# Two-layer transformer trunk: biased attention, gated convolution FFN, layer norm

A Trainium2 kernel in Tile, and a series of changes to it. Each change is traced through the code, then its result is given.

The kernel streams all weights as 724 halves of 128 x 1024 fp32; ScalarE and VectorE split each half into a rounded part `wh` and a remainder `wl`, four of each in flight, and TensorE sums three products of the parts in PSUM. Each half consumed is one slot: `take` splits ahead and emits the `before` entries due, the half's matmuls follow, and `step` emits the `behind` entries and advances the slot. The stages of one attention head are filed over five such slots, so that ScalarE and VectorE work lies between the projection matmuls. `project_out` adds the sums from PSUM to the scaled residual, gathers statistics, normalizes, and turns the result back into `xT` for the next block. Tile derives the semaphores from the tiles that each instruction reads and writes, in the order in which the code emits them.

## The inputs

The reference program's inputs, by name, type and shape:

~~~text
x: float32 [1, 256, 2048]
rel_bias: float32 [32, 16]
moba_w_qkv: float32 [1, 2048, 6144]
moba_w_o: float32 [1, 2048, 2048]
swa_w_kv: float32 [2048, 1024]
swa_w_q: float32 [1, 2048, 2048]
swa_sinks: float32 [1, 16]
swa_w_o: float32 [1, 2048, 2048]
ffn_w_up: float32 [2, 2048, 11008]
ffn_conv_w: float32 [2, 3, 11008]
ffn_conv_b: float32 [2, 11008]
ffn_w_down: float32 [2, 5504, 2048]
ln_g: float32 [2, 2, 2048]
ln_b: float32 [2, 2, 2048]
~~~

## The kernel

This version passes the check below.

~~~python
import math
from contextlib import ExitStack
import numpy as np
import concourse.bass as bass
import concourse.tile as tile
from concourse import mybir
from concourse.masks import make_identity
from concourse._compat import with_exitstack
F32 = mybir.dt.float32
F32R = mybir.dt.float32r
AF = mybir.ActivationFunctionType
ALU = mybir.AluOpType
AX = mybir.AxisListType
P = 128
T = 256
D = 2048
KB = D // P
NH = 16
KVH = 4
GRP = NH // KVH
DFF = 5504
FT = DFF // P
NCH = D // 512
NBUCKET = 32
MAXD = 128
WINDOW = 128
ALPHA = math.sqrt(2.0)
EPS = 1e-5
NEG = -1e30
SCALE = P ** -0.5
UL = 384
RAW_BUFS = 4
HALF_BUFS = 4
AHEAD = HALF_BUFS - 1
HW = 1024
@with_exitstack
def trunk(ctx: ExitStack, tc: tile.TileContext, wst, xT_in, x_in, relb, onehot, umask, sinks, conv_in, ln_g, ln_b, out):
    nc = tc.nc
    ctx.enter_context(tc.manual_schedule())
    const = ctx.enter_context(tc.tile_pool(name="const", bufs=1))
    wpool = ctx.enter_context(tc.tile_pool(name="wpool", bufs=RAW_BUFS))
    spool = ctx.enter_context(tc.tile_pool(name="spool", bufs=HALF_BUFS))
    psum = ctx.enter_context(tc.tile_pool(name="psum", bufs=4, space=bass.MemoryType.PSUM))
    dram = ctx.enter_context(tc.tile_pool(name="dram", bufs=1, space=bass.MemoryType.DRAM))
    stat = ctx.enter_context(tc.tile_pool(name="stat", bufs=4))
    gbp = ctx.enter_context(tc.tile_pool(name="gbp", bufs=1))
    n_halves = wst.shape[0]
    raws, halves = {}, {}
    todo = {"load": 0, "split": 0}
    def load_weights():
        u = todo["load"]
        if u < n_halves:
            raws[u] = wpool.tile([P, HW], F32, name="raw")
            nc.sync.dma_start(raws[u], wst[u])
            todo["load"] += 1
    def split_upto(i):
        while todo["split"] <= min(i, n_halves - 1):
            s = todo["split"]
            r = raws.pop(s)
            wh = spool.tile([P, HW], F32R, name="wh")
            wl = spool.tile([P, HW], F32R, name="wl")
            nc.scalar.activation(wh, r, AF.Copy)
            nc.vector.tensor_tensor(out=wl, in0=r, in1=wh.bitcast(F32), op=ALU.subtract)
            halves[s] = (wh, wl)
            todo["split"] += 1
            load_weights()
    slot = {"now": 0}
    before, behind = {}, {}
    def at(n, f, *a):
        before.setdefault(slot["now"] + n, []).append((f, a))
    def pe_at(n, f, *a):
        behind.setdefault(slot["now"] + n, []).append((f, a))
    def run(agenda):
        for n in sorted(n for n in agenda if n <= slot["now"]):
            for f, a in agenda.pop(n):
                f(*a)
    def step():
        run(behind)
        slot["now"] += 1
    nexth = {"i": 0}
    def take(ahead=AHEAD):
        i = nexth["i"]
        nexth["i"] += 1
        split_upto(i + ahead)
        run(before)
        return halves.pop(i)
    xT = const.tile([P, KB, 2 * T], F32R, name="xT")
    res = const.tile([P, 2, D], F32, name="res")
    with tc.tile_pool(name="x0", bufs=1) as x0p:
        xc = x0p.tile([P, KB, T], F32, name="xc")
        for k0, k1 in ((0, 2), (2, 4), (4, 8), (8, 12), (12, 16)):
            nc.sync.dma_start(xc[:, k0:k1], xT_in[:, k0:k1, :])
            if todo["load"] < RAW_BUFS:
                load_weights()
            nc.scalar.activation(xT[:, k0:k1, 0:T], xc[:, k0:k1], AF.Copy)
            nc.vector.tensor_tensor(out=xT[:, k0:k1, T:2 * T], in0=xc[:, k0:k1],
                                    in1=xT[:, k0:k1, 0:T].bitcast(F32), op=ALU.subtract)
            if k0 < 8:
                split_upto(todo["split"])
    def load_residual():
        for t in range(2):
            nc.gpsimd.dma_start(res[:, t, :], x_in[t * P:(t + 1) * P, :])
    at(24, load_residual)
    ident = const.tile([P, P], F32, name="ident")
    make_identity(nc, ident)
    eps = const.tile([P, 1], F32, name="eps")
    nc.vector.memset(eps, EPS)
    sk = const.tile([P, NH], F32, name="sk")
    nc.gpsimd.dma_start(sk, bass.AP(tensor=sinks.tensor, offset=sinks.offset, ap=[[0, P], [1, NH]]))
    nsk = const.tile([P, NH], F32, name="nsk")
    nc.vector.tensor_scalar(nsk, sk, -1.0, None, op0=ALU.mult)
    junk = const.tile([P, 1], F32, name="junk")
    ud = dram.tile([2, NH, UL], F32, name="ud")
    band = dram.tile([2, NH, P, 2 * P], F32, name="band")
    with tc.tile_pool(name="up", bufs=1) as up:
        rb = up.tile([NBUCKET, NH], F32, name="rb")
        nc.gpsimd.dma_start(rb, relb)
        oh = up.tile([NBUCKET, UL], F32, name="oh")
        nc.gpsimd.dma_start(oh, onehot)
        um = up.tile([NH, 2, UL], F32, name="um")
        nc.gpsimd.dma_start(um, umask)
        pu = psum.tile([P, 512], F32, name="at")
        nc.tensor.matmul(pu[:NH, :UL], rb, oh, start=True, stop=True)
        us = up.tile([NH, 2, UL], F32, name="us")
        for l in range(2):
            nc.vector.tensor_tensor(out=us[:, l], in0=pu[:NH, :UL], in1=um[:, l], op=ALU.add)
            nc.gpsimd.dma_start(ud[l], us[:, l])
    def spread_bias(l, h0, h1):
        a = ud[l, h0:h1, :]
        nc.gpsimd.dma_start(band[l, h0:h1], bass.AP(tensor=a.tensor, offset=a.offset + P - 1,
                                                    ap=[[UL, h1 - h0], [-1, P], [1, 2 * P]]))
    def load_bias(bias, l, h0, h1):
        nc.gpsimd.dma_start(bias[:, h0:h1, :], band[l, h0:h1].rearrange("h q j -> q h j"))
    def ws_unit(acc, ordered=True):
        def cols(w, j):
            return w[:, j * P:(j + 1) * P]
        o = acc[:, 0:T]
        if not ordered:
            pair = [take(AHEAD - i) for i in range(2)]
            for k in range(KB):
                wh, wl = pair[k // 8]
                nc.tensor.matmul(o, cols(wh, k % 8), xT[:, k, 0:T], start=(k == 0), stop=False)
                nc.tensor.matmul(o, cols(wl, k % 8), xT[:, k, 0:T], start=False, stop=False)
            for k in range(KB):
                nc.tensor.matmul(o, cols(pair[k // 8][0], k % 8), xT[:, k, T:2 * T], start=False, stop=(k == KB - 1))
            step()
            split_upto(nexth["i"])
            run(before)
            step()
            split_upto(nexth["i"] + 1)
            return
        for hf in range(2):
            wh, wl = take()
            for j in range(8):
                k = hf * 8 + j
                nc.tensor.matmul(acc, cols(wh, j), xT[:, k, :], start=(k == 0), stop=False)
                nc.tensor.matmul(o, cols(wl, j), xT[:, k, 0:T], start=False, stop=(k == KB - 1))
            step()
    class Moving:
        def __init__(self, src, nk):
            self.src, self.nk, self.half, self.pos = src, nk, None, 0
        def block(self, ahead=AHEAD):
            if self.pos % 2 == 0:
                self.half = take(ahead)
            j = self.pos % 2
            self.pos += 1
            return [w[:, j * 512:(j + 1) * 512] for w in self.half]
        def mm(self, acc, k, t, wh, wl):
            sh = self.src[:, k, t * P:(t + 1) * P]
            sl = self.src[:, k, T + t * P:T + (t + 1) * P]
            nc.tensor.matmul(acc, sh, wh, start=(k == 0), stop=False)
            nc.tensor.matmul(acc, sh, wl, start=False, stop=False)
            nc.tensor.matmul(acc, sl, wh, start=False, stop=(k == self.nk - 1))
        def tilewise(self, accs, k, n, done):
            blocks = [self.block(AHEAD - i // 2) for i in range(n)]
            for t in range(2):
                for i, (wh, wl) in enumerate(blocks):
                    self.mm(accs[t], k + i, t, wh, wl)
                    if t and i % 2:
                        step()
                        split_upto(nexth["i"] + i // 2)
                        run(before)
                done(t)
        def chunk(self, accs, early=None, late=None):
            k = 0
            if early:
                k = 2 * HALF_BUFS
                self.tilewise(accs, 0, k, early)
            last = min(2 * HALF_BUFS, self.nk) if late else 0
            if last:
                last -= (self.pos + self.nk - k - last) % 2
            while k < self.nk - last:
                wh, wl = self.block()
                for t in range(2):
                    self.mm(accs[t], k, t, wh, wl)
                k += 1
                if self.pos % 2 == 0:
                    step()
            if late:
                self.tilewise(accs, k, last, late)
    def acc_tile():
        return psum.tile([P, 512], F32, name="acc")
    def project_out(src, nk, li, after, preload):
        mv = Moving(src, nk)
        stats = stat.tile([P, 2, NCH, 6], F32, name="stats", bufs=1)
        gb = gbp.tile([P, 2, D], F32, name="gb")
        for i, a in enumerate((ln_g, ln_b)):
            nc.gpsimd.dma_start(gb[:, i], bass.AP(tensor=a.tensor, offset=a.offset + li * D, ap=[[0, P], [1, D]]))
        ag, rs = {}, {}
        def evac(n, t, acc):
            z = res[:, t, n * 512:(n + 1) * 512]
            nc.vector.scalar_tensor_tensor(z, z, ALPHA, acc, op0=ALU.mult, op1=ALU.add)
            nc.vector.bn_stats(stats[:, t, n, :], z)
        def moments(t):
            ag[t] = stat.tile([P, 2], F32, name="ag")
            nc.vector.bn_aggr(ag[t], stats[:, t, :, :])
            sd = stat.tile([P, 1], F32, name="sd")
            nc.scalar.activation(sd, ag[t][:, 1:2], AF.Sqrt, bias=eps, scale=1.0)
            if t:
                nc.scalar.activation(junk, eps, preload)
            rs[t] = stat.tile([P, 1], F32, name="rs")
            return sd
        def norm(t, c):
            cs = slice(c * 512, (c + 1) * 512)
            z = res[:, t, cs]
            nc.vector.scalar_tensor_tensor(z, z, ag[t][:, 0:1], gb[:, 0, cs], op0=ALU.subtract, op1=ALU.mult)
            nc.vector.scalar_tensor_tensor(z, z, rs[t], gb[:, 1, cs], op0=ALU.mult, op1=ALU.add)
            if not after:
                nc.sync.dma_start(out[t * P:(t + 1) * P, cs], z)
        def turn(t, c):
            pt = psum.tile([P, 512], F32, name="at")
            for j in range(4):
                k = 4 * c + j
                nc.tensor.transpose(pt[:, j * P:(j + 1) * P], res[:, t, k * P:(k + 1) * P], ident)
            nc.scalar.activation(xT[:, 4 * c:4 * c + 4, t * P:(t + 1) * P],
                                 pt.rearrange("p (a b) -> p a b", a=4), AF.Copy)
            return pt
        def low(t, c, pt):
            nc.vector.tensor_tensor(out=xT[:, 4 * c:4 * c + 4, T + t * P:T + (t + 1) * P],
                                    in0=pt.rearrange("p (a b) -> p a b", a=4),
                                    in1=xT[:, 4 * c:4 * c + 4, t * P:(t + 1) * P].bitcast(F32), op=ALU.subtract)
        def late(t):
            evac(NCH - 1, t, accs[t])
            if t == 0 or not after:
                sd = moments(t)
                nc.vector.reciprocal(rs[t], sd)
                for c in range(NCH):
                    norm(t, c)
                return
            pts = [turn(0, c) for c in range(2)]
            sd = moments(1)
            for c in range(2):
                low(0, c, pts[c])
            nc.vector.reciprocal(rs[1], sd)
            pts += [turn(0, c) for c in range(2, NCH)]
            norm(1, 0)
            low(0, 2, pts[2])
            norm(1, 1)
            low(0, 3, pts[3])
            norm(1, 2)
            norm(1, 3)
        for n in range(NCH):
            accs = [acc_tile(), acc_tile()]
            if n < NCH - 1:
                mv.chunk(accs)
                for t in range(2):
                    at(0, evac, n, t, accs[t])
            else:
                nc.scalar.activation(junk, eps, AF.Sqrt)
                mv.chunk(accs, late=late)
        def rest():
            pts = [turn(1, c) for c in range(NCH)]
            for c in range(NCH):
                low(1, c, pts[c])
        return rest
    def attention(pool, l, h, qT, vt, kT, bias, oT):
        at_tile = lambda: psum.tile([P, 512], F32, name="at")
        L = pool.tile([P, 3 * P], F32, name="L", bufs=3)
        PT = pool.tile([P, 3 * P], F32, name="PT", bufs=3)
        nm = stat.tile([P, 2], F32, name="nm")
        S = {}
        tiles = ((0, slice(0, P)), (1, slice(P, 3 * P)))
        def scores():
            S["ps"] = ps = at_tile()
            nc.tensor.matmul(ps[:, 0:P], qT[:, 0:P], kT[:, 0:P], start=True, stop=True)
            nc.tensor.matmul(ps[:, P:3 * P], qT[:, P:T], kT[:, 0:T], start=True, stop=True)
        def logits():
            for t, c in tiles:
                nc.vector.scalar_tensor_tensor(L[:, c], S["ps"][:, c], SCALE, bias[:, h, (1 - t) * P:2 * P],
                                               op0=ALU.mult, op1=ALU.add)
                nc.vector.reduce_max(nm[:, t:t + 1], L[:, c], axis=AX.X, negate=True)
            if l:
                nc.vector.tensor_scalar(nm, nm, nsk[:, h:h + 1], None, op0=ALU.min)
        def softmax():
            sm = stat.tile([P, 2], F32, name="sm")
            for t, c in tiles:
                nc.scalar.activation(L[:, c], L[:, c], AF.Exp, bias=nm[:, t:t + 1], scale=1.0, accum_out=sm[:, t:t + 1])
            if l:
                es = stat.tile([P, 2], F32, name="es")
                nc.scalar.activation(es, nm, AF.Exp, bias=sk[:, h:h + 1], scale=1.0)
                nc.vector.tensor_tensor(out=sm, in0=sm, in1=es, op=ALU.add)
            rs = stat.tile([P, 2], F32, name="rsm")
            nc.vector.reciprocal(rs, sm)
            for t, c in tiles:
                nc.vector.tensor_scalar(L[:, c], L[:, c], rs[:, t:t + 1], None, op0=ALU.mult)
        def transposes():
            S["pt"] = pt = at_tile()
            for j in range(3):
                nc.tensor.transpose(pt[:, j * P:(j + 1) * P], L[:, j * P:(j + 1) * P], ident)
        def probabilities():
            nc.scalar.activation(PT, S["pt"][:, 0:3 * P], AF.Copy)
        def values():
            S["po"] = po = at_tile()
            nc.tensor.matmul(po[:, 0:T], vt[:, 0, :], PT[:, 0:T], start=True, stop=False)
            nc.tensor.matmul(po[:, P:T], vt[:, 1, :], PT[:, T:T + P], start=False, stop=True)
        def outputs():
            po = S["po"]
            nc.scalar.activation(oT[:, h, 0:T], po[:, 0:T], AF.Copy)
            nc.vector.tensor_tensor(out=oT[:, h, T:2 * T], in0=po[:, 0:T], in1=oT[:, h, 0:T].bitcast(F32),
                                    op=ALU.subtract)
        pe_at(0, scores)
        at(1, logits)
        at(2, softmax)
        pe_at(2, transposes)
        at(3, probabilities)
        pe_at(3, values)
        at(4, outputs)
    def layer_attention(l, rest):
        with tc.tile_pool(name=f"att{l}", bufs=2) as pool:
            bias = pool.tile([P, NH, 2 * P], F32, name="bias", bufs=1)
            for i, h in enumerate(range(0, NH, 4)):
                at((8 - 4 * l) * i, spread_bias, l, h, h + 4)
                at((8 - 4 * l) * i, load_bias, bias, l, h, h + 4)
            oT = pool.tile([P, NH, 2 * T], F32R, name="oT", bufs=1)
            def v_group(early=None):
                mv = Moving(xT, KB)
                accs = [acc_tile(), acc_tile()]
                mv.chunk(accs, early=early)
                vt = pool.tile([P, 2, 512], F32, name="vt", bufs=1 if l else 2)
                def evac():
                    for t in range(2):
                        nc.scalar.activation(vt[:, t, :], accs[t], AF.Copy)
                at(0, evac)
                return vt
            def feat_unit(name, bufs):
                acc = acc_tile()
                ws_unit(acc)
                o = pool.tile([P, T], F32, name=name, bufs=bufs)
                def evac():
                    nc.scalar.activation(o, acc[:, T:2 * T], AF.Copy)
                    nc.vector.tensor_tensor(out=o, in0=acc[:, 0:T], in1=o, op=ALU.add)
                at(0, evac)
                return o
            if l == 0:
                for g in range(NH // 4):
                    vt = v_group()
                    for j in range(4):
                        h = 4 * g + j
                        q = feat_unit("qT", 4)
                        k = feat_unit("kT", 4)
                        attention(pool, l, h, q, vt[:, :, j * P:(j + 1) * P], k, bias, oT)
            else:
                vt = v_group(lambda t: rest() if t == 0 else None)
                ks = [feat_unit("kT", KVH) for _ in range(KVH)]
                for h in range(NH):
                    q = feat_unit("qT", 4)
                    j = h // GRP
                    attention(pool, l, h, q, vt[:, :, j * P:(j + 1) * P], ks[j], bias, oT)
            return project_out(oT, NH, 2 * l, True, AF.Gelu_apprx_tanh)
    def layer_ffn(l, rest):
        with tc.tile_pool(name=f"ffn{l}", bufs=2) as pool:
            aT = pool.tile([P, FT, 2 * T], F32R, name="aT", bufs=1)
            cw = pool.tile([P, FT, 2, 4], F32, name="cw", bufs=1)
            nc.gpsimd.dma_start(cw, conv_in[l])
            rest()
            def conv(i, s, acc, whole, c):
                w = cw[:, i, s, :]
                h = acc[:, 0:T]
                if not whole:
                    h = pool.tile([P, T], F32, name="h")
                    nc.scalar.activation(h, acc[:, T:2 * T], AF.Copy)
                    nc.vector.tensor_tensor(out=h, in0=acc[:, 0:T], in1=h, op=ALU.add)
                nc.vector.tensor_scalar(c, h, w[:, 2:3], w[:, 3:4], op0=ALU.mult, op1=ALU.add)
                nc.vector.scalar_tensor_tensor(c[:, 1:T], h[:, 0:T - 1], w[:, 1:2], c[:, 1:T], op0=ALU.mult, op1=ALU.add)
                nc.vector.scalar_tensor_tensor(c[:, 2:T], h[:, 0:T - 2], w[:, 0:1], c[:, 2:T], op0=ALU.mult, op1=ALU.add)
            def gate(i, g, v):
                nc.vector.tensor_tensor(out=g, in0=g, in1=v, op=ALU.mult)
            def store(i, g):
                nc.scalar.activation(aT[:, i, 0:T], g, AF.Copy)
                nc.vector.tensor_tensor(out=aT[:, i, T:2 * T], in0=g, in1=aT[:, i, 0:T].bitcast(F32), op=ALU.subtract)
            for i in range(FT):
                g, v = (pool.tile([P, T], F32, name=f"c{s}") for s in range(2))
                for s, c in enumerate((g, v)):
                    first = i == 0 and s == 0
                    acc = acc_tile()
                    ws_unit(acc, not first)
                    at(0, conv, i, s, acc, first, c)
                    if s == 0:
                        at(1, nc.scalar.activation, c, c, AF.Gelu_apprx_tanh)
                at(0, gate, i, g, v)
                at(1, store, i, g)
            return project_out(aT, FT, 2 * l + 1, l == 0, AF.Exp)
    rest = None
    for l in range(2):
        rest = layer_ffn(l, layer_attention(l, rest))
def _bucket(d):
    n = np.maximum(d, 0)
    me = NBUCKET // 2
    nf = np.maximum(n, 1).astype(np.float32)
    large = me + (np.log(nf / np.float32(me)) / np.float32(math.log(MAXD / me)) * np.float32(NBUCKET - me)).astype(np.int32)
    return np.where(n < me, n, np.minimum(large, NBUCKET - 1))
def _consts():
    d = 2 * P - 1 - np.arange(UL)
    onehot = (_bucket(d)[None, :] == np.arange(NBUCKET)[:, None]).astype(np.float32)
    m0 = np.where(d >= 0, 0.0, NEG).astype(np.float32)
    m1 = np.where((d >= 0) & (d < WINDOW), 0.0, NEG).astype(np.float32)
    return onehot, np.broadcast_to(np.stack([m0, m1]), (NH, 2, UL)).copy()
def _still(w):
    k, n = w.shape
    return w.reshape(2, k // P // 2, P, n // P, P).transpose(3, 0, 2, 1, 4).reshape(n // P, 2, P, HW)
def _moving(w):
    k, n = w.shape
    b = w.reshape(k // P, P, n // 512, 512).transpose(2, 0, 1, 3).reshape(-1, 2, P, 512)
    return b.transpose(0, 2, 1, 3).reshape(-1, P, HW)
def _stream(w_qkv, w_o0, w_kv, w_q, w_o1, w_up, w_down):
    parts = []
    q, k, v = (w_qkv[:, i * D:(i + 1) * D] for i in range(3))
    for g in range(4):
        c = slice(512 * g, 512 * (g + 1))
        parts.append(_moving(v[:, c]))
        parts.append(np.stack([_still(q[:, c]), _still(k[:, c])], 1).reshape(-1, P, HW))
    def ffn(l):
        up = w_up[l]
        parts.append(np.stack([_still(up[:, :DFF]), _still(up[:, DFF:])], 1).reshape(-1, P, HW))
        parts.append(_moving(w_down[l]))
    parts.append(_moving(w_o0))
    ffn(0)
    parts.append(_moving(w_kv[:, 512:]))
    parts.append(_still(w_kv[:, :512]).reshape(-1, P, HW))
    parts.append(_still(w_q).reshape(-1, P, HW))
    parts.append(_moving(w_o1))
    ffn(1)
    return np.concatenate(parts, 0)
def kernel(**inputs):
    import concourse.bacc as _bacc
    from concourse.bass_utils import run_bass_kernel_spmd as _run
    a = {k: np.asarray(v) for k, v in inputs.items()}
    x = a["x"].reshape(T, D)
    onehot, umask = _consts()
    cv = np.concatenate([a["ffn_conv_w"], a["ffn_conv_b"][:, None, :]], 1)
    cv = cv.reshape(2, 4, 2, FT, P).transpose(0, 4, 3, 2, 1)
    host = {
        "wst": _stream(a["moba_w_qkv"][0], a["moba_w_o"][0], a["swa_w_kv"], a["swa_w_q"][0], a["swa_w_o"][0],
                       a["ffn_w_up"], a["ffn_w_down"]),
        "xT": x.reshape(T, KB, P).transpose(2, 1, 0),
        "x": x,
        "rel_bias": a["rel_bias"],
        "onehot": onehot,
        "umask": umask,
        "sinks": a["swa_sinks"],
        "conv": cv,
        "ln_g": a["ln_g"].reshape(4, D),
        "ln_b": a["ln_b"].reshape(4, D),
    }
    nc = _bacc.Bacc("TRN2", target_bir_lowering=False, num_devices=1)
    arrays, ap = {}, {}
    for name, v in host.items():
        v = np.ascontiguousarray(v)
        arrays[f"in_{name}_dram"] = v
        ap[name] = nc.dram_tensor(f"in_{name}_dram", v.shape, mybir.dt.from_np(v.dtype), kind="ExternalInput").ap()
    o = nc.dram_tensor("out_0_dram", (T, D), F32, kind="ExternalOutput").ap()
    with tile.TileContext(nc) as tc:
        trunk(tc, ap["wst"], ap["xT"], ap["x"], ap["rel_bias"], ap["onehot"], ap["umask"], ap["sinks"], ap["conv"],
              ap["ln_g"], ap["ln_b"], o)
    r = _run(nc, [arrays], core_ids=[0])
    return r.results[0]["out_0_dram"].reshape(1, T, D)
~~~

## The check

Each version is built for the chip and then run in the instruction-level simulator with its race detector on. The run must end, and the outputs must be finite and agree with the reference within bounds. A version can fail by a data race (a PSUM bank conflict among them), a semaphore race, a deadlock, NaN or inf, wrong values, a read of memory that it has not written, or a refusal by the build. The simulator fills memory that was never written with NaN and refuses most reads of bytes that still belong to an earlier tile. Tile gives a tile its slot at its first write; tiles of one tag take their slots in the order in which the code first writes them, while other ready work may be reordered; a deadlock over slots is found when the kernel is built.

## Change 1, to the kernel above

~~~diff
--- before.py
+++ after.py
@@ -66,8 +66,9 @@
             load_weights()
     slot = {"now": 0}
     before, behind = {}, {}
-    def at(n, f, *a):
-        before.setdefault(slot["now"] + n, []).append((f, a))
+    def at(n, f, *a, first=False):
+        fs = before.setdefault(slot["now"] + n, [])
+        fs.insert(0 if first else len(fs), (f, a))
     def pe_at(n, f, *a):
         behind.setdefault(slot["now"] + n, []).append((f, a))
     def run(agenda):
@@ -349,7 +350,7 @@
                 def evac():
                     nc.scalar.activation(o, acc[:, T:2 * T], AF.Copy)
                     nc.vector.tensor_tensor(out=o, in0=acc[:, 0:T], in1=o, op=ALU.add)
-                at(0, evac)
+                at(0, evac, first=True)
                 return o
             if l == 0:
                 for g in range(NH // 4):
~~~

The change gives at a first flag that puts an entry at the head of its slot's list, and feat_unit uses it for its evac. Two things are to be checked: whether no entry that evac now overtakes has to precede it for a qT, kT or acc slot to come free, and whether scores is still emitted after the evac of both its operands.

`evac` of `feat_unit` reads `acc` and writes `o`. Let S be the slot in which a head calls `attention`. The entries that `evac` can overtake are `softmax` or `outputs` of earlier heads, the bias transfers and `load_residual`; none of them touches `qT`, `kT` or `acc`. A `qT` slot comes free through `scores` of the head four earlier, emitted at least 22 slots before in layer 0 and 8 in layer 1. `kT` in layer 0 has the same four buffers and a distance of 24 slots, and in layer 1 four tiles for four buffers. The `evac` of `v_group` runs at the first `take` of the next unit, two slots ahead of that unit's own `evac`.

`pe_at(0, scores)` files under S in `behind`, and the last operand's `evac` files under S in `before`. The `take` of slot S calls `run(before)`, a half's matmuls follow, and only then does `step()` call `run(behind)`. The other operand was copied in an earlier slot. The position inside the `before` list cannot place `evac` behind `scores`.

Verdict: it passes the check.

Result: the version passed the check.

## Change 2, on top of change 1

~~~diff
--- before.py
+++ after.py
@@ -113,19 +113,20 @@
     junk = const.tile([P, 1], F32, name="junk")
     ud = dram.tile([2, NH, UL], F32, name="ud")
     band = dram.tile([2, NH, P, 2 * P], F32, name="band")
-    with tc.tile_pool(name="up", bufs=1) as up:
-        rb = up.tile([NBUCKET, NH], F32, name="rb")
+    def bias_table(pool):
+        rb = pool.tile([NBUCKET, NH], F32, name="rb", bufs=1)
+        oh = pool.tile([NBUCKET, UL], F32, name="oh", bufs=1)
+        us = pool.tile([NH, 2, UL], F32, name="us", bufs=1)
         nc.gpsimd.dma_start(rb, relb)
-        oh = up.tile([NBUCKET, UL], F32, name="oh")
         nc.gpsimd.dma_start(oh, onehot)
-        um = up.tile([NH, 2, UL], F32, name="um")
-        nc.gpsimd.dma_start(um, umask)
-        pu = psum.tile([P, 512], F32, name="at")
-        nc.tensor.matmul(pu[:NH, :UL], rb, oh, start=True, stop=True)
-        us = up.tile([NH, 2, UL], F32, name="us")
-        for l in range(2):
-            nc.vector.tensor_tensor(out=us[:, l], in0=pu[:NH, :UL], in1=um[:, l], op=ALU.add)
-            nc.gpsimd.dma_start(ud[l], us[:, l])
+        nc.gpsimd.dma_start(us, umask)
+        def table():
+            pu = psum.tile([P, 512], F32, name="at")
+            nc.tensor.matmul(pu[:NH, :UL], rb, oh, start=True, stop=True)
+            for l in range(2):
+                nc.vector.tensor_tensor(out=us[:, l], in0=pu[:NH, :UL], in1=us[:, l], op=ALU.add)
+                nc.gpsimd.dma_start(ud[l], us[:, l])
+        pe_at(3, table)
     def spread_bias(l, h0, h1):
         a = ud[l, h0:h1, :]
         nc.gpsimd.dma_start(band[l, h0:h1], bass.AP(tensor=a.tensor, offset=a.offset + P - 1,
@@ -322,16 +323,18 @@
         pe_at(0, scores)
         at(1, logits)
         at(2, softmax)
-        pe_at(2, transposes)
-        at(3, probabilities)
-        pe_at(3, values)
-        at(4, outputs)
+        pe_at(3, transposes)
+        at(4, probabilities)
+        pe_at(4, values)
+        at(5, outputs)
     def layer_attention(l, rest):
         with tc.tile_pool(name=f"att{l}", bufs=2) as pool:
+            if l == 0:
+                bias_table(pool)
             bias = pool.tile([P, NH, 2 * P], F32, name="bias", bufs=1)
             for i, h in enumerate(range(0, NH, 4)):
-                at((8 - 4 * l) * i, spread_bias, l, h, h + 4)
-                at((8 - 4 * l) * i, load_bias, bias, l, h, h + 4)
+                at(4 + (8 - 4 * l) * i, spread_bias, l, h, h + 4)
+                at(4 + (8 - 4 * l) * i, load_bias, bias, l, h, h + 4)
             oT = pool.tile([P, NH, 2 * T], F32R, name="oT", bufs=1)
             def v_group(early=None):
                 mv = Moving(xT, KB)
~~~

The change builds the bias table inside the first attention pool at a later slot, adds the mask in place in us, and delays the bias transfers and the attention stages from transposes onward. Two things are to be checked: whether table writes ud before the first spread_bias reads it, and whether every head's outputs fills oT before project_out reads that head.

`bias_table(pool)` is called at slot 0, so `pe_at(3, table)` files under slot 3. Each half of the first V group is one slot, and the `step()` that ends slot 3 emits the matmul, the in-place adds and `nc.gpsimd.dma_start(ud[l], us[:, l])` for both layers. The first `spread_bias` is filed at 4 and is emitted by the `take` of slot 4, after those stores. The Trainium skill's page "DMA: Bandwidth & Descriptors" says that a shared queue does not order two DMAs; here Tile sees a write and then a read of `ud` and adds the wait. The add reads and writes the same elements of `us`, after the mask's load. Head 0's `logits` comes at slot 13.

Let S be the slot in which head 15 calls `attention`. Its `outputs` is filed at S+5. `project_out` starts at S with two blocks per half, so `k` = 14 and 15 are read in slot S+7. Layer 1 spaces heads two slots apart: head 14 is filled at S+3, and head 13 at S+1 for a read in S+6. Layer 0 spaces them four apart, so head 14 is filled at S+1. Every read follows its writer. `L`, now held until the `transposes` three slots after a head's call, has three buffers, so its buffer is next written seven slots after that call at the earliest; `vt` of layer 0's group g is last read at slot 24g+28 and its buffer is rewritten at 24g+56.

Verdict: it passes the check.

Result: the version passed the check.

## Change 3, to the kernel above

~~~diff
--- before.py
+++ after.py
@@ -321,10 +321,10 @@
         pe_at(0, scores)
         at(1, logits)
         at(2, softmax)
-        pe_at(2, transposes)
-        at(3, probabilities)
-        pe_at(3, values)
-        at(4, outputs)
+        pe_at(3, transposes)
+        at(4, probabilities)
+        pe_at(4, values)
+        at(5, outputs)
     def layer_attention(l, rest):
         with tc.tile_pool(name=f"att{l}", bufs=2) as pool:
             bias = pool.tile([P, NH, 2 * P], F32, name="bias", bufs=1)
~~~

The change runs transposes, probabilities, values and outputs of each attention head one slot later. Two things are to be checked: whether the buffers of L, PT, vt and the at tag suffice for the longer lives of their tiles, and whether outputs of the last heads is emitted before project_out reads their part of oT.

Let S be the slot in which a head calls `attention`. `L` is first written by `logits` at S+1 and last read by `transposes`, now at S+3. Layer 1 spaces heads two slots apart, so the head that reuses its buffer, three later, writes at S+7. `PT` is written and read in slot S+4. Each `at` tile is written behind one slot and read in the next one's `before`: `ps` at S and S+1, `pt` at S+3 and S+4, `po` at S+4 and S+5. Slot S+4 adds the `po` of this head and the `ps` of the head two later, two of four banks. In layer 0 `vt` of group g is last read at slot 24g+28, and its buffer is rewritten by group g+2 at 24g+56; layer 1 has one `vt` tile.

For head 15 `outputs` is now filed at S+5. `project_out` begins at S and reads two blocks of `oT` per slot, so head 15 is read in S+7. In layer 1 head 14 is filled at S+3 and read in S+7, and head 13 at S+1 and read in S+6. The `take` of a slot emits `outputs` ahead of that slot's matmuls, so each read follows its write.

Verdict: it passes the check.

Result: the version passed the check.

## Change 4, to the kernel above

~~~diff
--- before.py
+++ after.py
@@ -329,8 +329,8 @@
         with tc.tile_pool(name=f"att{l}", bufs=2) as pool:
             bias = pool.tile([P, NH, 2 * P], F32, name="bias", bufs=1)
             for i, h in enumerate(range(0, NH, 4)):
-                at((8 - 4 * l) * i, spread_bias, l, h, h + 4)
-                at((8 - 4 * l) * i, load_bias, bias, l, h, h + 4)
+                at(4 + (8 - 4 * l) * i, spread_bias, l, h, h + 4)
+                at(4 + (8 - 4 * l) * i, load_bias, bias, l, h, h + 4)
             oT = pool.tile([P, NH, 2 * T], F32R, name="oT", bufs=1)
             def v_group(early=None):
                 mv = Moving(xT, KB)
~~~

The change queues every spread_bias and load_bias four slots later in both layers. Two things are to be checked: whether each group of four heads has its part of bias loaded before logits of its first head in layer 0, and whether the same holds in layer 1, where the groups are four slots apart and heads follow every two slots.

In layer 0 the entries for group i are filed under slot 4 + 8i: 4, 12, 20 and 28. One group of heads costs 8 halves of V and 16 halves of Q and K, 24 slots. The first head of group i calls `attention` at slot 24i + 12, and `at(1, logits)` puts its read of `bias` at 24i + 13: 13, 37, 61 and 85. Each `load_bias` is emitted nine or more slots ahead of its reader, and `spread_bias` stands just ahead of it in the same list. Tile orders the two transfers through `band`, and `ud` is written at the start of `trunk`.

In layer 1, counted from its first slot, the entries fall at 4 + 4i: 4, 8, 12 and 16. V takes 8 slots, the four `kT` units take 8 more, and each head then takes two, so head 0 calls `attention` at 18. The first head of group i has its `logits` at 8i + 19: 19, 27, 35 and 43. The last load, at 16, is emitted ahead of even the first of them. Slot 4 is reached inside `tilewise`, whose fourth `step()` is followed by `run(before)`. Every column of `bias` is written before it is read.

Verdict: it passes the check.

Result: the version passed the check.

## Change 5, to the kernel above

~~~diff
--- before.py
+++ after.py
@@ -71,9 +71,8 @@
     def pe_at(n, f, *a):
         behind.setdefault(slot["now"] + n, []).append((f, a))
     def run(agenda):
-        for n in sorted(n for n in agenda if n <= slot["now"]):
-            for f, a in agenda.pop(n):
-                f(*a)
+        for f, a in agenda.pop(slot["now"], []):
+            f(*a)
     def step():
         run(behind)
         slot["now"] += 1
~~~

The change makes run execute only the entries filed under the current slot, instead of every entry filed under that slot or an earlier one. Two things are to be checked: whether the evac entries of project_out run when a chunk over FT blocks ends within a half, and whether run(before) visits every slot that ws_unit and tilewise step through.

`project_out` makes one `Moving` for all four chunks, and `block` calls `take` only when `self.pos % 2 == 0`. In the FFN `nk` is `FT` = 43. Chunk 0 takes a half for `k` = 42, leaves `pos` at 43, and does no `step()`. `at(0, evac, n, t, accs[t])` then files both `evac` entries under the current slot s, whose `run(before)` has already run. Chunk 1's first block uses the other part of that half, `pos` becomes 44, and `step()` moves the slot to s+1. The next `take` pops only s+1, so the entries under s are never emitted. Chunk 2 ends at `pos` 129 and loses its entries in the same way.

So `nc.vector.bn_stats(stats[:, t, n, :], z)` runs only for n = 1 and 3. In layer 0's FFN, `late(0)` reaches `nc.vector.bn_aggr(ag[t], stats[:, t, :, :])`, which reads all four. `stats` has `bufs=1`, and its bytes for n = 0 and 2 still belong to the tile of the attention's `project_out`, where 16 blocks end every chunk on a whole half.

The other place holds: the unordered `ws_unit` and `tilewise` reach `run(before)` in each slot they step through. The read in `bn_aggr` is refused, and `res` lacks two chunks of the sum besides.

Verdict: it reads memory that it has not written, or goes out of bounds.

Result: the version read memory that it had not written, or went out of bounds.

~~~text
RuntimeError: Attempt to read data for sbuf tensor stats_8076 (id: 1227) accessed memory that's potentially conflicting with
  - stats_2703 (line 204, id: 433)
~~~

## Change 6, on top of change 2

~~~diff
--- before.py
+++ after.py
@@ -102,6 +102,13 @@
         for t in range(2):
             nc.gpsimd.dma_start(res[:, t, :], x_in[t * P:(t + 1) * P, :])
     at(24, load_residual)
+    up = ctx.enter_context(tc.tile_pool(name="up", bufs=1))
+    rb = up.tile([NBUCKET, NH], F32, name="rb")
+    oh = up.tile([NBUCKET, UL], F32, name="oh")
+    us = up.tile([NH, 2, UL], F32, name="us")
+    nc.gpsimd.dma_start(rb, relb)
+    nc.gpsimd.dma_start(oh, onehot)
+    nc.gpsimd.dma_start(us, umask)
     ident = const.tile([P, P], F32, name="ident")
     make_identity(nc, ident)
     eps = const.tile([P, 1], F32, name="eps")
@@ -113,20 +120,13 @@
     junk = const.tile([P, 1], F32, name="junk")
     ud = dram.tile([2, NH, UL], F32, name="ud")
     band = dram.tile([2, NH, P, 2 * P], F32, name="band")
-    def bias_table(pool):
-        rb = pool.tile([NBUCKET, NH], F32, name="rb", bufs=1)
-        oh = pool.tile([NBUCKET, UL], F32, name="oh", bufs=1)
-        us = pool.tile([NH, 2, UL], F32, name="us", bufs=1)
-        nc.gpsimd.dma_start(rb, relb)
-        nc.gpsimd.dma_start(oh, onehot)
-        nc.gpsimd.dma_start(us, umask)
-        def table():
-            pu = psum.tile([P, 512], F32, name="at")
-            nc.tensor.matmul(pu[:NH, :UL], rb, oh, start=True, stop=True)
-            for l in range(2):
-                nc.vector.tensor_tensor(out=us[:, l], in0=pu[:NH, :UL], in1=us[:, l], op=ALU.add)
-                nc.gpsimd.dma_start(ud[l], us[:, l])
-        pe_at(3, table)
+    def bias_table():
+        pu = psum.tile([P, 512], F32, name="at")
+        nc.tensor.matmul(pu[:NH, :UL], rb, oh, start=True, stop=True)
+        for l in range(2):
+            nc.vector.tensor_tensor(out=us[:, l], in0=pu[:NH, :UL], in1=us[:, l], op=ALU.add)
+            nc.gpsimd.dma_start(ud[l], us[:, l])
+    pe_at(3, bias_table)
     def spread_bias(l, h0, h1):
         a = ud[l, h0:h1, :]
         nc.gpsimd.dma_start(band[l, h0:h1], bass.AP(tensor=a.tensor, offset=a.offset + P - 1,
@@ -329,8 +329,6 @@
         at(5, outputs)
     def layer_attention(l, rest):
         with tc.tile_pool(name=f"att{l}", bufs=2) as pool:
-            if l == 0:
-                bias_table(pool)
             bias = pool.tile([P, NH, 2 * P], F32, name="bias", bufs=1)
             for i, h in enumerate(range(0, NH, 4)):
                 at(4 + (8 - 4 * l) * i, spread_bias, l, h, h + 4)
~~~

The change moves rb, oh and us to an up pool that stays open for the whole kernel, loads them early, and queues bias_table once from trunk. Two things are to be checked: whether SBUF holds the up pool together with aT and the other tiles of layer_ffn, and whether bias_table writes ud before the first spread_bias reads it.

`up` is entered with `ctx.enter_context`, so it stays open to the end of `trunk`. Per partition `rb` takes 64 bytes, `oh` 1,536 and `us` 3,072, in all 4,672; a tile on fewer partitions still reserves its bytes on all 128. Beside it stay `xT` 32,768, `res` 16,384, `raw` 16,384, `wh` and `wl` 32,768, `gb` 16,384 and `ident` 512. With `up` that is 119,872 bytes, before the small tiles of `stat`.

The Trainium skill's page "SBUF — State Buffer" gives about 208 KiB usable per partition, 212,992 bytes, which leaves 93,120. The pool of `layer_attention` needs 74,752 and fits. The pool of `layer_ffn` needs 43 x 512 x 4 = 88,064 for `aT`, 1,376 for `cw`, and 6,144 for two buffers each of `h`, `c0` and `c1`: 95,584 bytes. That is at least 2,464 more than is left, so allocation ends at `ffn0`.

The other place is in order: `pe_at(3, bias_table)` is filed at slot 0, and its stores to `ud` end slot 3, ahead of the first `spread_bias` in slot 4. The build stops before that order is ever exercised.

Verdict: the build refuses it.

Result: the version was refused by the build.

~~~text
ValueError: Not enough space for pool "ffn0" with 93.34375 kb per partition, max_allocated=0 in MemoryType.SB. There was 89.53125 kb per partition left
  Pool allocated at kernel.py:373
  line 475, in kernel: trunk(tc, ap["wst"], ap["xT"], ap["x"], ap["rel_bias"], ap["onehot"], ap["umask"], ap["sinks"], ap["conv"],
~~~

## Change 7, on top of change 4

~~~diff
--- before.py
+++ after.py
@@ -101,6 +101,13 @@
         for t in range(2):
             nc.gpsimd.dma_start(res[:, t, :], x_in[t * P:(t + 1) * P, :])
     at(24, load_residual)
+    up = ctx.enter_context(tc.tile_pool(name="up", bufs=1))
+    rb = up.tile([NBUCKET, NH], F32, name="rb")
+    oh = up.tile([NBUCKET, UL], F32, name="oh")
+    us = up.tile([NH, 2, UL], F32, name="us")
+    nc.gpsimd.dma_start(rb, relb)
+    nc.gpsimd.dma_start(oh, onehot)
+    nc.gpsimd.dma_start(us, umask)
     ident = const.tile([P, P], F32, name="ident")
     make_identity(nc, ident)
     eps = const.tile([P, 1], F32, name="eps")
@@ -112,19 +119,13 @@
     junk = const.tile([P, 1], F32, name="junk")
     ud = dram.tile([2, NH, UL], F32, name="ud")
     band = dram.tile([2, NH, P, 2 * P], F32, name="band")
-    with tc.tile_pool(name="up", bufs=1) as up:
-        rb = up.tile([NBUCKET, NH], F32, name="rb")
-        nc.gpsimd.dma_start(rb, relb)
-        oh = up.tile([NBUCKET, UL], F32, name="oh")
-        nc.gpsimd.dma_start(oh, onehot)
-        um = up.tile([NH, 2, UL], F32, name="um")
-        nc.gpsimd.dma_start(um, umask)
+    def bias_table():
         pu = psum.tile([P, 512], F32, name="at")
         nc.tensor.matmul(pu[:NH, :UL], rb, oh, start=True, stop=True)
-        us = up.tile([NH, 2, UL], F32, name="us")
         for l in range(2):
-            nc.vector.tensor_tensor(out=us[:, l], in0=pu[:NH, :UL], in1=um[:, l], op=ALU.add)
+            nc.vector.tensor_tensor(out=us[:, l], in0=pu[:NH, :UL], in1=us[:, l], op=ALU.add)
             nc.gpsimd.dma_start(ud[l], us[:, l])
+    pe_at(3, bias_table)
     def spread_bias(l, h0, h1):
         a = ud[l, h0:h1, :]
         nc.gpsimd.dma_start(band[l, h0:h1], bass.AP(tensor=a.tensor, offset=a.offset + P - 1,
~~~

The change keeps an up pool open for the whole kernel, loads the mask into us and adds to it in place, and defers the table's matmul and stores to bias_table. Two things are to be checked: whether bias_table is emitted before the first spread_bias reads ud, and whether SBUF has room for the up pool beside the tiles of layer_ffn.

`pe_at(3, bias_table)` is reached while `slot["now"]` is 0, so the table is filed under slot 3 and emitted by the `step()` that ends the fourth half of the first V group. The version it starts from files the first `spread_bias` under 4, and the `take` of slot 4 emits it after the stores to `ud`. This order holds, and `us` is loaded before the add that updates it.

The `up` pool was closed by its `with` block; now `ctx` keeps it open. It reserves 64 bytes for `rb`, 1,536 for `oh` and 3,072 for `us`, 4,672 per partition. Also resident are `xT` and the `wh` and `wl` pairs at 32,768 each, `res`, `raw` and `gb` at 16,384 each, and `ident` at 512. The sum is 119,872 bytes.

About 208 KiB are usable, 212,992 bytes, so less than 93,120 remain once the `stat` tiles are counted. `layer_attention` asks for 74,752 and is served. `layer_ffn` then asks for `aT` 88,064, `cw` 1,376 and 6,144 for `h`, `c0` and `c1`, in all 95,584 bytes. Its pool cannot be placed, and the build ends there.

Verdict: the build refuses it.

Result: the version was refused by the build.

~~~text
ValueError: Not enough space for pool "ffn0" with 93.34375 kb per partition, max_allocated=0 in MemoryType.SB. There was 89.53125 kb per partition left
  Pool allocated at kernel.py:372
  line 474, in kernel: trunk(tc, ap["wst"], ap["xT"], ap["x"], ap["rel_bias"], ap["onehot"], ap["umask"], ap["sinks"], ap["conv"],
~~~

## Change 8, on top of change 2

~~~diff
--- before.py
+++ after.py
@@ -102,6 +102,13 @@
         for t in range(2):
             nc.gpsimd.dma_start(res[:, t, :], x_in[t * P:(t + 1) * P, :])
     at(24, load_residual)
+    up = ctx.enter_context(tc.tile_pool(name="up", bufs=1))
+    rb = up.tile([NBUCKET, NH], F32, name="rb")
+    oh = up.tile([NBUCKET, UL], F32, name="oh")
+    us = up.tile([NH, 2, UL], F32, name="us")
+    nc.gpsimd.dma_start(rb, relb)
+    nc.gpsimd.dma_start(oh, onehot)
+    nc.gpsimd.dma_start(us, umask)
     ident = const.tile([P, P], F32, name="ident")
     make_identity(nc, ident)
     eps = const.tile([P, 1], F32, name="eps")
@@ -329,8 +336,6 @@
         at(5, outputs)
     def layer_attention(l, rest):
         with tc.tile_pool(name=f"att{l}", bufs=2) as pool:
-            if l == 0:
-                bias_table(pool)
             bias = pool.tile([P, NH, 2 * P], F32, name="bias", bufs=1)
             for i, h in enumerate(range(0, NH, 4)):
                 at(4 + (8 - 4 * l) * i, spread_bias, l, h, h + 4)
~~~

The change adds a kernel-long up pool with loaded rb, oh and us tiles, and removes the call to bias_table from layer_attention. Two things are to be checked: whether the up pool fits in SBUF while the tiles of layer_ffn are live, and whether ud receives the bias table before spread_bias reads it.

The added pool is entered on `ctx` and lives as long as `trunk`. Its tiles `rb`, `oh` and `us` take 64 + 1,536 + 3,072 = 4,672 bytes of every partition. The long-lived tiles beside it include `xT` 32,768, `wh` and `wl` 32,768, `res` 16,384, `raw` 16,384, `gb` 16,384 and `ident` 512, which makes 119,872 together.

Of some 212,992 usable bytes, 93,120 remain, less the `stat` tiles. `layer_attention` needs 74,752: `bias` 16,384, `oT` 32,768, `vt` 8,192, `qT` and `kT` 8,192, `L` and `PT` 9,216. It fits. `layer_ffn` needs 88,064 for `aT` with `FT` = 43, 1,376 for `cw` and 6,144 for `h`, `c0` and `c1`: 95,584. The request is larger than what is left, and the build refuses the `ffn0` pool.

The second place is a fault as well. `ud` is written only in `table` inside `bias_table`, and the diff removes its one call, so `spread_bias` in slot 4 would copy unwritten memory into `band`. That shows only when the kernel runs, and the refusal comes while it is still being built.

Verdict: the build refuses it.

Result: the version was refused by the build.

~~~text
ValueError: Not enough space for pool "ffn0" with 93.34375 kb per partition, max_allocated=0 in MemoryType.SB. There was 89.53125 kb per partition left
  Pool allocated at kernel.py:380
  line 482, in kernel: trunk(tc, ap["wst"], ap["xT"], ap["x"], ap["rel_bias"], ap["onehot"], ap["umask"], ap["sinks"], ap["conv"],
~~~
